# Reordering of the kernel tail: g2 row broadcast, last combine of the expert outputs, and the load of the second layernorm's gain and bias

A Trainium2 kernel in raw Bass, reviewed for correctness before it was run.

## The reference

~~~python
import jax
import jax.numpy as jnp
from jax import lax
import numpy as np
D_MODEL = 2048
BATCH = 1
SEQ = 128
DEPTH = 1
DEC_BATCH = 1
DEC_SEQ = 128
PAST_LEN = 128
GRID_W = 64
GLA_W = D_MODEL // 2
CONV_W = D_MODEL - GLA_W
GLA_HEADS = 4
DV_HEAD = GLA_W // GLA_HEADS
DK_HEAD = DV_HEAD // 2
GLA_DK = GLA_HEADS * DK_HEAD
GATE_RANK = 16
GATE_TAU = 16.0
CHUNK = 64
CONV_K = 31
N_EXPERTS = 16
N_GROUPS = 4
EXPERTS_PER_GROUP = N_EXPERTS // N_GROUPS
TOP_K = 2
MOE_FF = D_MODEL // 2
EXPERT_BLOCK = 128
DEEPNORM_ALPHA = (2 * DEPTH) ** 0.25
DEEPNORM_BETA = (8 * DEPTH) ** -0.25
EPS = 1e-5
V_START = 2 * GLA_DK
V_END = V_START + GLA_W
SPLIT_POINTS = (GLA_DK, 2 * GLA_DK, V_END, V_END + GLA_W, V_END + GLA_W + GATE_RANK, V_END + GLA_W + 2 * GATE_RANK)
IN_COLS = SPLIT_POINTS[-1] + 2 * CONV_W
kernel_name = 'hybrid_gla_conformer_moe_diffusion_step'
def _layernorm(x, g, b):
    xf = x.astype(jnp.float32)
    mu = jnp.mean(xf, axis=-1, keepdims=True)
    xc = xf - mu
    var = jnp.mean(xc * xc, axis=-1, keepdims=True)
    return (xc * lax.rsqrt(var + EPS) * g + b).astype(x.dtype)
def _pos_embed_2d(rows):
    n_freq = D_MODEL // 4
    omega = 1.0 / (10000.0 ** (jnp.arange(n_freq, dtype=jnp.float32) / n_freq))
    t = jnp.arange(rows * GRID_W)
    pr = (t // GRID_W).astype(jnp.float32)[:, None] * omega
    pc = (t % GRID_W).astype(jnp.float32)[:, None] * omega
    return jnp.concatenate([jnp.sin(pr), jnp.cos(pr), jnp.sin(pc), jnp.cos(pc)], axis=-1)
def _gla_chunk_scan(q, k, v, g, s0):
    bsz, nh, t, _ = q.shape
    n = t // CHUNK
    blk = lambda a: a.reshape(bsz, nh, n, CHUNK, a.shape[-1])
    q, k, v, g = blk(q), blk(k), blk(v), blk(g)
    b = jnp.cumsum(g, axis=3)
    b_last = b[:, :, :, -1:, :]
    q_t = q * jnp.exp(b)
    k_t = k * jnp.exp(-b)
    causal = jnp.tril(jnp.ones((CHUNK, CHUNK), dtype=bool))
    attn = jnp.where(causal, jnp.einsum('bhnid,bhnjd->bhnij', q_t, k_t), 0.0)
    o_intra = jnp.einsum('bhnij,bhnje->bhnie', attn, v)
    kv = jnp.einsum('bhnjd,bhnje->bhnde', k * jnp.exp(b_last - b), v)
    decay = jnp.exp(b_last[:, :, :, 0, :])
    def step(s, inp):
        d, u = inp
        return d[..., None] * s + u, s
    s_fin, s_start = lax.scan(step, s0, (jnp.moveaxis(decay, 2, 0), jnp.moveaxis(kv, 2, 0)))
    o_inter = jnp.einsum('bhnid,nbhde->bhnie', q_t, s_start)
    return (o_intra + o_inter).reshape(bsz, nh, t, -1), s_fin
def _gla_bidir(q, k, v, g_f, g_b, s0_f, s0_b):
    o_f, s_f = _gla_chunk_scan(q, k, v, g_f, s0_f)
    flip = lambda a: jnp.flip(a, axis=2)
    o_b, s_b = _gla_chunk_scan(flip(q), flip(k), flip(v), flip(g_b), s0_b)
    return o_f + flip(o_b), s_f, s_b
def _mixer(h, s0_f, s0_b, w_in, w_gate_up, b_gate, gla_norm_g, w_dw, b_dw, conv_ln_g, conv_ln_b, w_out):
    bsz, t, _ = h.shape
    proj = h @ w_in
    q, k, v, r, zf, zb, pw = jnp.split(proj, SPLIT_POINTS, axis=-1)
    heads = lambda a: a.reshape(bsz, t, GLA_HEADS, -1).transpose(0, 2, 1, 3).astype(jnp.float32)
    q = heads(q) * (DK_HEAD ** -0.5)
    k = heads(k)
    v = heads(v)
    g_f = heads(jax.nn.log_sigmoid((zf @ w_gate_up[0] + b_gate[0]).astype(jnp.float32)) / GATE_TAU)
    g_b = heads(jax.nn.log_sigmoid((zb @ w_gate_up[1] + b_gate[1]).astype(jnp.float32)) / GATE_TAU)
    o, s_f, s_b = _gla_bidir(q, k, v, g_f, g_b, s0_f.astype(jnp.float32), s0_b.astype(jnp.float32))
    o = o * lax.rsqrt(jnp.mean(o * o, axis=-1, keepdims=True) + EPS)
    o = o.transpose(0, 2, 1, 3).reshape(bsz, t, GLA_W) * gla_norm_g
    y_gla = (o * jax.nn.silu(r.astype(jnp.float32))).astype(h.dtype)
    u = pw[..., :CONV_W] * jax.nn.sigmoid(pw[..., CONV_W:])
    u = lax.conv_general_dilated(u, w_dw[:, None, :], window_strides=(1,),
                                 padding=((CONV_K // 2, CONV_K // 2),),
                                 dimension_numbers=('NWC', 'WIO', 'NWC'),
                                 feature_group_count=CONV_W) + b_dw
    y_conv = jax.nn.silu(_layernorm(u, conv_ln_g, conv_ln_b))
    out = jnp.concatenate([y_gla, y_conv], axis=-1) @ w_out
    return out, s_f, s_b
def _routed_experts(hf, expert_idx, gate, w_g, w_u, w_d):
    n_tok, d = hf.shape
    m = n_tok * TOP_K
    flat_e = expert_idx.reshape(-1)
    order = jnp.argsort(flat_e)
    sorted_e = flat_e[order]
    tok = (order // TOP_K).astype(jnp.int32)
    w_sorted = gate.reshape(-1)[order]
    counts = jnp.bincount(flat_e, length=N_EXPERTS)
    padded = (counts + EXPERT_BLOCK - 1) // EXPERT_BLOCK * EXPERT_BLOCK
    pad_end = jnp.cumsum(padded)
    pad_start = pad_end - padded
    start = jnp.cumsum(counts) - counts
    dest = pad_start[sorted_e] + jnp.arange(m) - start[sorted_e]
    n_blk = (m + N_EXPERTS * (EXPERT_BLOCK - 1) + EXPERT_BLOCK - 1) // EXPERT_BLOCK
    p = n_blk * EXPERT_BLOCK
    buf_tok = jnp.zeros((p,), jnp.int32).at[dest].set(tok)
    buf_w = jnp.zeros((p,), hf.dtype).at[dest].set(w_sorted.astype(hf.dtype))
    blk_e = jnp.minimum(jnp.searchsorted(pad_end, jnp.arange(n_blk) * EXPERT_BLOCK, side='right'), N_EXPERTS - 1)
    def run_block(args):
        e, idx, wt = args
        xb = hf[idx]
        hb = jax.nn.silu(xb @ w_g[e]) * (xb @ w_u[e])
        return ((hb @ w_d[e]) * wt[:, None]).astype(hf.dtype)
    out = lax.map(run_block, (blk_e, buf_tok.reshape(n_blk, EXPERT_BLOCK), buf_w.reshape(n_blk, EXPERT_BLOCK)))
    return jnp.zeros_like(hf).at[buf_tok].add(out.reshape(p, d))
def _moe(h, w_router, b_router, w_g, w_u, w_d):
    bsz, t, d = h.shape
    hf = h.reshape(-1, d)
    n_tok = hf.shape[0]
    logits = (hf @ w_router).astype(jnp.float32) + b_router
    probs = jax.nn.softmax(logits, axis=-1)
    pg = probs.reshape(n_tok, N_GROUPS, EXPERTS_PER_GROUP)
    group_score = lax.top_k(pg, TOP_K)[0].sum(axis=-1)
    g_sel = jnp.argmax(group_score, axis=-1)
    in_group = pg[jnp.arange(n_tok), g_sel]
    top_p, top_local = lax.top_k(in_group, TOP_K)
    expert_idx = (g_sel[:, None] * EXPERTS_PER_GROUP + top_local).astype(jnp.int32)
    gate = top_p / jnp.sum(top_p, axis=-1, keepdims=True)
    return _routed_experts(hf, expert_idx, gate, w_g, w_u, w_d).reshape(bsz, t, d)
def _layer(x, cond, s0_f, s0_b, w_mod, b_mod, mixer_w, ln1_g, ln1_b, ln2_g, ln2_b, moe_w):
    mod = (cond @ w_mod + b_mod)[:, None, :]
    sh1, sc1, g1, sh2, sc2, g2 = jnp.split(mod, 6, axis=-1)
    m, s_f, s_b = _mixer(x * (1 + sc1) + sh1, s0_f, s0_b, *mixer_w)
    x = _layernorm(DEEPNORM_ALPHA * x + g1 * m, ln1_g, ln1_b)
    f = _moe(x * (1 + sc2) + sh2, *moe_w)
    x = _layernorm(DEEPNORM_ALPHA * x + g2 * f, ln2_g, ln2_b)
    return x, s_f, s_b
def setup_inputs(seed: int = 0) -> dict:
    key = jax.random.key(seed)
    ks = jax.random.split(key, 32)
    nrm = lambda kk, shape, s: jax.random.normal(kk, shape, jnp.float32) * s
    x_prompt = nrm(ks[0], (BATCH, SEQ, D_MODEL), 1.0)
    x_sample = nrm(ks[1], (DEC_BATCH, DEC_SEQ, D_MODEL), 1.0)
    state_gla = nrm(ks[2], (DEC_BATCH, DEPTH, 2, GLA_HEADS, DK_HEAD, DV_HEAD), 0.5)
    c = nrm(ks[3], (DEC_BATCH, D_MODEL), 1.0)
    c_ctx = nrm(ks[4], (D_MODEL,), 1.0)
    w_mod = nrm(ks[5], (DEPTH, D_MODEL, 6 * D_MODEL), 0.5 * D_MODEL ** -0.5)
    b_mod = nrm(ks[6], (DEPTH, 6 * D_MODEL), 0.02)
    w_in = nrm(ks[7], (DEPTH, D_MODEL, IN_COLS), D_MODEL ** -0.5)
    w_in = w_in.at[:, :, V_START:V_END].multiply(DEEPNORM_BETA)
    w_gate_up = nrm(ks[8], (DEPTH, 2, GATE_RANK, GLA_DK), GATE_RANK ** -0.5)
    b_gate = nrm(ks[9], (DEPTH, 2, GLA_DK), 0.5)
    gla_norm_g = 1.0 + nrm(ks[10], (DEPTH, GLA_W), 0.05)
    w_dw = nrm(ks[11], (DEPTH, CONV_K, CONV_W), CONV_K ** -0.5)
    b_dw = nrm(ks[12], (DEPTH, CONV_W), 0.02)
    conv_ln_g = 1.0 + nrm(ks[13], (DEPTH, CONV_W), 0.05)
    conv_ln_b = nrm(ks[14], (DEPTH, CONV_W), 0.02)
    w_out = nrm(ks[15], (DEPTH, GLA_W + CONV_W, D_MODEL), DEEPNORM_BETA * (GLA_W + CONV_W) ** -0.5)
    ln1_g = 1.0 + nrm(ks[16], (DEPTH, D_MODEL), 0.05)
    ln1_b = nrm(ks[17], (DEPTH, D_MODEL), 0.02)
    ln2_g = 1.0 + nrm(ks[18], (DEPTH, D_MODEL), 0.05)
    ln2_b = nrm(ks[19], (DEPTH, D_MODEL), 0.02)
    w_router = nrm(ks[20], (D_MODEL, N_EXPERTS), D_MODEL ** -0.5)
    b_router = nrm(ks[21], (N_EXPERTS,), 0.01)
    w_e_gate = nrm(ks[22], (DEPTH, N_EXPERTS, D_MODEL, MOE_FF), D_MODEL ** -0.5)
    w_e_up = nrm(ks[23], (DEPTH, N_EXPERTS, D_MODEL, MOE_FF), D_MODEL ** -0.5)
    w_e_down = nrm(ks[24], (DEPTH, N_EXPERTS, MOE_FF, D_MODEL), DEEPNORM_BETA * MOE_FF ** -0.5)
    return {'x_prompt': x_prompt, 'x_sample': x_sample, 'state_gla': state_gla, 'c': c, 'c_ctx': c_ctx,
            'w_mod': w_mod, 'b_mod': b_mod, 'w_in': w_in, 'w_gate_up': w_gate_up, 'b_gate': b_gate,
            'gla_norm_g': gla_norm_g, 'w_dw': w_dw, 'b_dw': b_dw, 'conv_ln_g': conv_ln_g, 'conv_ln_b': conv_ln_b,
            'w_out': w_out, 'ln1_g': ln1_g, 'ln1_b': ln1_b, 'ln2_g': ln2_g, 'ln2_b': ln2_b,
            'w_router': w_router, 'b_router': b_router, 'w_e_gate': w_e_gate, 'w_e_up': w_e_up, 'w_e_down': w_e_down}
def reference(x_prompt, x_sample, state_gla, c, c_ctx, w_mod, b_mod, w_in, w_gate_up, b_gate, gla_norm_g,
              w_dw, b_dw, conv_ln_g, conv_ln_b, w_out, ln1_g, ln1_b, ln2_g, ln2_b,
              w_router, b_router, w_e_gate, w_e_up, w_e_down):
    def layer_weights(l):
        mixer_w = (w_in[l], w_gate_up[l], b_gate[l], gla_norm_g[l], w_dw[l], b_dw[l], conv_ln_g[l], conv_ln_b[l], w_out[l])
        moe_w = (w_router, b_router, w_e_gate[l], w_e_up[l], w_e_down[l])
        return mixer_w, moe_w
    cond_ctx = jax.nn.silu(c_ctx)[None, :]
    zero_state = jnp.zeros((x_prompt.shape[0], GLA_HEADS, DK_HEAD, DV_HEAD), jnp.float32)
    xp = x_prompt
    states = []
    for l in range(DEPTH):
        mixer_w, moe_w = layer_weights(l)
        xp, s_f, s_b = _layer(xp, cond_ctx, zero_state, zero_state, w_mod[l], b_mod[l], mixer_w,
                              ln1_g[l], ln1_b[l], ln2_g[l], ln2_b[l], moe_w)
        states.append(jnp.stack([s_f, s_b], axis=1))
    new_state_gla = jnp.stack(states, axis=1).astype(x_prompt.dtype)
    rows = x_sample.shape[1] // GRID_W
    cond_lat = jax.nn.silu(c)
    xs = x_sample + _pos_embed_2d(rows).astype(x_sample.dtype)
    for l in range(DEPTH):
        mixer_w, moe_w = layer_weights(l)
        xs, _, _ = _layer(xs, cond_lat, state_gla[:, l, 0], state_gla[:, l, 1], w_mod[l], b_mod[l], mixer_w,
                          ln1_g[l], ln1_b[l], ln2_g[l], ln2_b[l], moe_w)
    return (xp, xs, new_state_gla)
_drawn_inputs = setup_inputs
def setup_inputs(seed=0):
    import zlib
    import numpy as np
    out = dict(_drawn_inputs(seed))
    spreads = {}
    factors = {'state_gla': 5.958,
     'gla_norm_g': 14.95,
     'b_dw': 5.073,
     'conv_ln_g': 19.645,
     'conv_ln_b': 28.518,
     'ln2_b': 2.918,
     'b_router': 20.668}
    for name, (base, spread) in spreads.items():
        noise = np.random.default_rng([zlib.crc32(name.encode()), seed]).standard_normal(out[name].shape)
        drawn = base * np.exp(spread * noise) if base else spread * noise
        out[name] = jnp.asarray(drawn.astype(out[name].dtype))
    for name, factor in factors.items():
        out[name] = (out[name] * factor).astype(out[name].dtype)
    return out
~~~

## The kernel before

This version passed the check below.

Parts that the change does not touch are left out, as marked.

~~~python
from contextlib import ExitStack
import concourse.bass as bass
from concourse import mybir
ALU = mybir.AluOpType
ACT = mybir.ActivationFunctionType
F32 = mybir.dt.float32
I32 = mybir.dt.int32
U32 = mybir.dt.uint32
AX = mybir.AxisListType
P = 128
G = 2
D = 2048
KT = D // P
BANK = 512
NQ = D // BANK
HEADS, DK, DV = 4, 128, 256
HALF = 64
CAP = 128
BLK = 32
NBLK = CAP // BLK
GLA_W = CONV_W = 1024
CC = CONV_W // P
TAPS, PAD = 31, 15
RANK = 16
NE, NGRP, PER = 16, 4, 4
FF = 1024
FT = FF // P
EPS = 1e-5
ALPHA = 2.0 ** 0.25
TAU = 16.0
QSCALE = DK ** -0.5
SLOTS = 8
UNIT = 2048
SEG_UNITS = KT
PASS_UNITS = 8
PASSES_IN = 5
PASS_COL = (4128, 3104, 0, 1024, 2048)
Z_COL = 3072
GATE_BANKS = {1: (1, 2), 0: (2, 3)}
U_BANKS = (5, 6, 0, 5)
BACK_BANKS = ((6, 0), (1, 6))
H2T_BANKS = (0, 1, 2, 7)
STEP_UNITS = 24
PRE_UNITS = 6 * SEG_UNITS + (PASSES_IN + 2) * PASS_UNITS
MAX_EXTRA = G * P * 2 // (CAP + 1)
NSTEP = NE + MAX_EXTRA
C_ID, C_INCF, C_RESTF, C_INCB, C_RESTB, C_BEFORE, C_ONES, C_IOTA, C_SEL = [P * i for i in range(9)]
C_SUM = C_SEL + 8 * P
C_KEY = C_SUM + 2
C_J = C_KEY + 32
C_EXP = C_J + 16 * MAX_EXTRA
C_OFF = C_EXP + NSTEP + 1
C_END = C_OFF + NSTEP + 1
def hybrid_step(nc, x_prompt, x_sample, state_gla, c, c_ctx, w_mod, b_mod, w_in, w_gate_up, b_gate,
# ... lines 55 to 57 left out
    with ExitStack() as ctx:
        def sb(name, shape, dt=F32):
            return ctx.enter_context(nc.sbuf_tensor(name, shape, dt))
        def sem(name):
            return ctx.enter_context(nc.semaphore(name))
        ps = [ctx.enter_context(nc.psum_tensor(f"bank{i}", [P, BANK], F32)) for i in range(8)]
# ... lines 64 to 123 left out
        UW = P + 2 * PAD
# ... lines 125 to 130 left out
        XT = part(work, 0, KT, CAP)
# ... lines 132 to 183 left out
        x1_rdy, added, g2_ps, g2_ev, t_g2f, t_base, t_mul, t_var, t_sd, t_nrm, t_gain, out_s = [sem(n) for n in (
            "x1_ready", "all_but_last_step_added", "g2_ps", "g2_evacuated", "tail_g2_f", "tail_base", "tail_last_g2_f", "tail_var", "tail_sd", "tail_normed",
            "tail_gained", "out_done")]
        t_out = [sem("y_prompt_ready"), sem("y_sample_ready")]
# ... lines 188 to 275 left out
        def _(pool):
            for t in (condT[:, :, :], modrow[:, :, :], lnrow[:, :, :], wgu, attnT, uT):
                nc.gpsimd.memset(t, 0.0).then_inc(s_zero, 1)
            nc.gpsimd.memset(zT, 1.0).then_inc(s_zero, 1)
# ... lines 280 to 283 left out
            def add_segment(s):
                pool.wait_ge(seg_out, s - 1)
                nc.gpsimd.tensor_tensor(modrow[:, s - 2, :], modrow[:, s - 2, :], segrow, ALU.add).then_inc(seg_add, 1)
            gates(1)
            pool.wait_ge(s_bmod, 32)
# ... lines 289 to 291 left out
            pool.wait_ge(ln_v, 2)
            nc.gpsimd.memset(acc, 0.0).then_inc(st_add, 8)
            nc.gpsimd.memset(wselT, 0.0).then_inc(st_wT, 1)
            pool.wait_ge(h2_rdy, 2)
            nc.gpsimd.memset(ye, 0.0).then_inc(bk_y, 1)
            pool.wait_ge(lg_ps, 2)
            nc.gpsimd.memset(yf, 0.0).then_inc(bk_yf, 64)
            pool.wait_ge(xn_rdy, 2)
            pool.wait_ge(s_lnb, 32)
            for g in range(G):
                nc.gpsimd.tensor_tensor(xres[:, g, :], xres[:, g, :], lng, ALU.mult).then_inc(pch, 1)
            for g in range(G):
                pool.wait_ge(pch, g + 1)
                nc.gpsimd.tensor_tensor(xres[:, g, :], xres[:, g, :], lnb, ALU.add).then_inc(x1_rdy, 1)
            for g in range(G):
                pool.wait_ge(x1_rdy, g + 1)
                nc.gpsimd.tensor_scalar(xres[:, g, :], xres[:, g, :], ALPHA, None, ALU.mult).then_inc(pch, 1)
            pool.wait_ge(added, 1)
            for q in range(NQ):
                cs = slice(q * BANK, (q + 1) * BANK)
                pool.wait_ge(g2_ev, NQ + q + 1)
                nc.gpsimd.tensor_tensor(acc[:, 1, cs], acc[:, 1, cs], g2b[:, 1, cs], ALU.mult).then_inc(t_g2f, 1)
                pool.wait_ge(t_g2f, q + 1)
                pool.wait_ge(pch, 2 * G)
                nc.gpsimd.tensor_tensor(acc[:, 1, cs], acc[:, 1, cs], xres[:, 1, cs], ALU.add).then_inc(t_base, 1)
            pool.wait_ge(s_ln2, 32)
            pool.wait_ge(t_nrm, 1)
            nc.gpsimd.tensor_tensor(acc[:, 0, :], acc[:, 0, :], lng, ALU.mult).then_inc(t_gain, 1)
            pool.wait_ge(t_gain, 1)
            nc.gpsimd.tensor_tensor(acc[:, 0, :], acc[:, 0, :], lnb, ALU.add).then_inc(t_out[0], 1)
        @block.scalar
        def _(act):
# ... lines 324 to 344 left out
            for g in range(G):
                act.dma_start(modrow[g:97 + g:32, :, :], mod_rows[:, 2:6, :]).then_inc(s_bmod, 16)
            for i, w in enumerate((ln1_g, ln1_b)):
                for g in range(G):
# ... lines 349 to 356 left out
            for kt in range(KT):
                q, j = divmod(kt, NQ)
                act.wait_ge(col_rdy, q + 1)
                nc.scalar.activation(hT[:, kt, P:2 * P], hT[:, kt, P:2 * P], ACT.Identity,
# ... lines 361 to 369 left out
            act.dma_start(wr[:, :, :], w_router.rearrange("(k p) e -> p k e", p=P)).then_inc(s_wr, 16)
            act.dma_start(br[:, :], b_router.partition_broadcast(P)).then_inc(s_wr, 16)
            act.wait_ge(z_ps, 1)
            nc.scalar.copy(zT[0:32, :], ps[6][0:32, 0:256]).then_inc(z_ev, 1)
# ... lines 374 to 399 left out
            for gi, g in enumerate((1, 0)):
# ... lines 401 to 413 left out
                if g == 1:
                    for i in range(G * CC):
                        cg, cc = divmod(i, CC)
                        act.wait_ge(cT_ps, i // 4 + 1)
                        nc.scalar.activation(hT[:, CC + cc, cg * P:(cg + 1) * P], ps[1][:, (i % 4) * P:(i % 4 + 1) * P],
# ... lines 419 to 432 left out
            def broadcast(dst, place, signal):
                for g in range(G):
                    for q in range(NQ):
                        r = 32 * q + g
                        act.dma_start(dst[:, g, q * BANK:(q + 1) * BANK],
                                      modrow[r:r + 1, place, :].unsqueeze(1).broadcast_to([1, P, BANK])).then_inc(signal, 16)
            act.wait_ge(o_rdy, 8)
            act.wait_ge(cT_ps, 4)
# ... lines 441 to 448 left out
                nc.scalar.activation(small[:, 40 + g:41 + g], small[:, 37 + 2 * g:38 + 2 * g], ACT.Sqrt,
                                     bias=small[:, 63:64]).then_inc(ln_s, 1)
                for b in range(2):
                    act.wait_ge(h2T_ps, 4 * g + 2 * b + 2)
                    nc.scalar.copy(hT[:, 4 * (2 * b + 1):4 * (2 * b + 2), g * P:(g + 1) * P],
                                   ps[H2T_BANKS[2 * b + 1]][:, :].rearrange("p (k t) -> p k t", k=4)).then_inc(h2T_s, 1)
            act.wait_ge(h2_rdy, 2)
            act.dma_start(lng, ln1_g[0].partition_broadcast(P)).then_inc(s_lnb, 16)
            act.dma_start(lnb, ln1_b[0].partition_broadcast(P)).then_inc(s_lnb, 16)
            act.wait_ge(lmax, 1)
            for g in range(G):
                nc.scalar.activation(rt[:, 1, g * NE:(g + 1) * NE], rt[:, 0, g * NE:(g + 1) * NE], ACT.Exp,
                                     bias=small[:, 44 + g:45 + g], accum_out=small[:, 48 + g:49 + g]).then_inc(lexp, 1)
            def expert(t, b0):
                pass
            def blocks(t, b0, v):
                act.wait_ge(used, t * STEP_UNITS + (PRE_UNITS + 16))
                for b in range(v):
                    if b >= 2:
                        act.wait_ge(bk_h, b0 + (b - 1))
                    nc.scalar.activation(hs[:, b % 2, :], ps[b][:, 0:256], ACT.Silu).then_inc(bk_hs, 1)
                act.wait_ge(st_cmb, t * 8 + 8)
                act.wait_ge(st_wN, t + 1)
                nc.scalar.copy(wselT, wselN).then_inc(st_wT, 1)
                act.wait_ge(used, t * STEP_UNITS + (PRE_UNITS + 24))
                act.wait_ge(bk_yf, b0 * 64 + 64)
                for b in range(v):
                    nc.scalar.copy(ye[:, b, :], ps[4 + b][:, :]).then_inc(bk_y, 1)
                    act.wait_ge(bk_y, b0 + (b + 2))
                    for q in range(4):
                        act.dma_start(yf[seg_slice(b), q * BANK:(q + 1) * BANK],
                                      ye[seg_slice(q), b, :]).then_inc(bk_yf, 16)
            def full(t, b0):
                act.wait_ge(used, t * STEP_UNITS + (PRE_UNITS + 16))
                for hf in range(2):
                    if hf:
                        act.wait_ge(bk_h, b0 + 2)
                    nc.scalar.activation(hs1, ps[hf][:, :], ACT.Silu).then_inc(bk_hs, 2)
                act.wait_ge(st_cmb, t * 8 + 8)
                act.wait_ge(st_wN, t + 1)
                nc.scalar.copy(wselT, wselN).then_inc(st_wT, 1)
                act.wait_ge(used, t * STEP_UNITS + (PRE_UNITS + 24))
                for q in range(2):
                    nc.scalar.copy(yf[:, q * BANK:(q + 1) * BANK], ps[4 + q][:, :]).then_inc(bk_y, 2)
            for_steps(act, expert, blocks, full)
            act.wait_ge(x1_rdy, 2)
            act.dma_start(lng, ln2_g[0].partition_broadcast(P)).then_inc(s_ln2, 16)
            act.dma_start(lnb, ln2_b[0].partition_broadcast(P)).then_inc(s_ln2, 16)
            for j in range(G * NQ):
                g, q = divmod(j, NQ)
                act.wait_ge(g2_ps, j + 1)
                nc.scalar.copy(g2b[:, g, q * BANK:(q + 1) * BANK], ps[4 + j % 2][:, :]).then_inc(g2_ev, 1)
            for g in range(G):
                act.wait_ge(t_var, g + 1)
                nc.scalar.activation(small[:, 40 + g:41 + g], small[:, 37 + 2 * g:38 + 2 * g], ACT.Sqrt,
                                     bias=small[:, 63:64]).then_inc(t_sd, 1)
            act.wait_ge(t_out[0], 1)
            act.dma_start(y_prompt[0], acc[:, 0, :]).then_inc(out_s, 16)
            for i in range(2):
                cs = slice(i * D // 2, (i + 1) * D // 2)
                act.wait_ge(t_out[1], i + 1)
                act.dma_start(y_sample[0, :, cs], acc[:, 1, cs]).then_inc(out_s, 16)
            act.wait_ge(out_s, 48)
        @block.tensor
        def _(pe):
            n = 0
            mm = nc.tensor.matmul
            tr = nc.tensor.transpose
            def arrive():
                pe.wait_ge(slot[n % SLOTS], 16 * (n // SLOTS + 1))
            pe.wait_ge(s_const, 16)
            pe.wait_ge(s_rows, 96)
            pe.wait_ge(silu_c, 1)
            tr(ps[6][:, 0:88], rows[:, :], ident[0:88, 0:88]).then_inc(rows_ps, 1)
            pe.wait_ge(s_tap, 32)
            for cc in range(CC):
                last = tr(ps[7][:, cc * 32:cc * 32 + 32], taprow[0:32, cc * P:(cc + 1) * P], ident[0:32, 0:32])
            last.then_inc(tap_ps, 1)
            def seg_units(bank, kts):
                nonlocal n
                for kt in kts:
                    arrive()
                    for q in range(NQ):
                        last = mm(ps[bank][seg_slice(q), :], condT[:, kt, :],
                                  ring[:, n % SLOTS, q * BANK:(q + 1) * BANK], start=(kt == 0), stop=(kt == KT - 1))
                    last.then_inc(used, 1)
                    n += 1
            def first_mod(qb):
                nonlocal n
                for s in range(2):
                    if qb:
                        pe.wait_ge(part_ev, 2 * qb - 1 + s)
                    for u in range(4):
                        arrive()
                        for i in range(4):
                            last = mm(ps[4 + s][seg_slice(i), :], condT[:, 4 * u + i, :],
                                      ring[:, n % SLOTS, i * BANK:(i + 1) * BANK], start=(u == 0), stop=(u == 3))
                        last.then_inc(used, 1)
                        n += 1
            def mod_columns(qb):
                if qb:
                    pe.wait_ge(col_rdy, qb)
                for s in range(2):
                    pe.wait_ge(part_ev, 2 * qb + s + 1)
                    for j in range(NQ):
                        c0 = 8 * s + 2 * j
                        last = mm(ps[6][:, c0:c0 + 2], modpart[:, s, j * P:(j + 1) * P], const[:, C_SUM:C_SUM + 2],
                                  start=True, stop=True)
                last.then_inc(col_ps, 1)
            def wide_pass(bank, us=range(PASS_UNITS), before=None, after=None):
                nonlocal n
                for u in us:
                    arrive()
                    for i in range(2):
                        kt = 2 * u + i
                        for k in range(4):
                            if before and kt == 0:
                                before(k)
                            g, hf = divmod(k, 2)
                            last = mm(ps[bank[k]][:, :], hT[:, kt, g * P:(g + 1) * P],
                                      ring[:, n % SLOTS, i * 1024 + hf * BANK:i * 1024 + (hf + 1) * BANK],
                                      start=(kt == 0), stop=(kt == KT - 1))
# ... lines 571 to 601 left out
            for kt in range(KT):
                last = mm(ps[6][0:32, 0:256], wz[:, kt, :], hT[:, kt, :], start=(kt == 0), stop=(kt == KT - 1))
            last.then_inc(z_ps, 1)
            def gates(g, banks):
                for d in range(2):
                    mm(ps[banks[d]][:, :], zT[:, g * P:(g + 1) * P], wgu[:, d, :], start=True, stop=True).then_inc(gate_ps, 1)
            def u_transposed():
                pe.wait_ge(ev[1], 4)
                for i in range(G * CC):
                    g, cc = divmod(i, CC)
                    b = i // 4
                    if i == 12:
# ... lines 614 to 617 left out
            for p in range(1, PASSES_IN):
                def free_bank(k):
                    if p == 1 and k == 0:
                        pe.wait_ge(part_ev, 8)
                    if p == 1 and k == 2:
                        pe.wait_ge(z_ev, 1)
                    if p >= 2 and k == 0:
                        pe.wait_ge(ev[p - 2], 4)
                    if p == 2 and k == 0:
                        pe.wait_ge(gate_out, 4)
                    if p == 3 and k == 0:
                        pe.wait_ge(uT_ev, 4)
                    if p == 4 and k == 0:
                        pe.wait_ge(gate_out, 8)
                    if k == 3:
                        pe.wait_ge(ev[p - 1], 1)
                def after(u):
                    s = 2 + (p - 1) // 2
                    if u == 0 and p == 1:
                        pe.wait_ge(tap_rdy, 2)
                    if u == 0 and p == 3:
                        pe.wait_ge(seg_out, 1)
                    seg_units(7, [8 * ((p - 1) % 2) + u])
                    if p == 1 and u == 2:
                        pe.wait_ge(ev[0], 4)
                        pe.wait_ge(z_ev, 1)
                        pe.wait_ge(s_wgu, 48)
                        gates(1, GATE_BANKS[1])
                    if p == 2 and u == 1:
                        u_transposed()
                    if p == 4 and u in (1, 4):
                        g = (u - 1) // 3
                        if g == 0:
# ... lines 651 to 656 left out
                        last.then_inc(back_ps, 1)
                    if p == 3 and u == 1:
                        pe.wait_ge(ev[2], 4)
                        gates(0, GATE_BANKS[0])
# ... lines 661 to 663 left out
            def decays(gi, g):
# ... lines 665 to 671 left out
                for d in range(2):
                    for h in range(HEADS):
                        last = mm(ps[2 + d][:, h * P:(h + 1) * P], gg[:, g, d, h * P:(h + 1) * P], incl[d],
                                  start=True, stop=True)
                    last.then_inc(a_ps, 1)
                for d in range(2):
                    mm(ps[4 + d][:, :], rest[d], gg[:, g, d, :], start=True, stop=True).then_inc(a_ps, 1)
                for i in range(2):
                    for h in range(HEADS):
                        last = tr(ps[6 + i][:, h * P:(h + 1) * P], qk[:, g, i * 512 + h * P:i * 512 + (h + 1) * P], ident)
                    last.then_inc(a_ps, 1)
            def kv(g, chunk, signal):
                for d in range(2):
                    r = slice(HALF * chunk[d], HALF * chunk[d] + HALF)
                    for h in range(HEADS):
                        last = mm(ps[4 + 2 * d + h // 2][:, (h % 2) * DV:(h % 2 + 1) * DV],
                                  kdec[r, d, h * P:(h + 1) * P], vv[r, g, h * DV:(h + 1) * DV], start=True, stop=True)
                        if h % 2:
                            last.then_inc(signal, 1)
            def scores(gi, g):
                pe.wait_ge(a_rdy, 8 * (gi + 1))
                for d in range(2):
                    for h in range(HEADS):
                        last = mm(ps[2 + d][:, h * P:(h + 1) * P], kTt[:, d, h, :], qTt[:, d, h, :],
                                  start=True, stop=True)
                    last.then_inc(at_ps, 1)
                kv(g, (0, 1), kv_ps)
            def outputs(gi, g):
# ... lines 700 to 703 left out
                for h in range(HEADS):
                    o = ps[2 + h // 2][:, (h % 2) * DV:(h % 2 + 1) * DV]
                    v = vv[:, g, h * DV:(h + 1) * DV]
                    mm(o, attnT[:, 0, h, :], v, start=True, stop=False)
                    parts = [(0, 1, smid), (1, 0, smid)]
                    if g == 1:
                        parts += [(0, 0, s0), (1, 1, s0)]
                    mm(o, attnT[:, 1, h, :], v, start=False, stop=False)
                    for i, (d, ch, st) in enumerate(parts):
                        r = slice(HALF * ch, HALF * ch + HALF)
                        last = mm(o[r, :], qTt[:, d, h, r], st[:, d, h, :], start=False,
                                  stop=(i >= len(parts) - 2))
                    if h % 2:
# ... lines 717 to 745 left out
            for i in range(G * 8):
                g, kt = divmod(i, 8)
                last = tr(ps[2 + i // 4][:, (i % 4) * P:(i % 4 + 1) * P], vv[:, g, kt * P:(kt + 1) * P], ident)
                if i % 4 == 3:
# ... lines 750 to 755 left out
            for g in range(G):
                pe.wait_ge(h2_rdy, g + 1)
                for b in range(4):
                    if g:
                        pe.wait_ge((h2T_v, h2T_s)[b % 2], b // 2 + 1)
                    for i in range(4):
                        kt = 4 * b + i
                        last = tr(ps[H2T_BANKS[b]][:, i * P:(i + 1) * P], h2[:, g, kt * P:(kt + 1) * P], ident)
                    last.then_inc(h2T_ps, 1)
                seg_units(3, (range(8, 10), range(10, 11))[g])
                if g == 0:
                    pe.wait_ge(s_wr, 32)
                pe.wait_ge(h2T_v, 2 * (g + 1))
                pe.wait_ge(h2T_s, 2 * (g + 1))
                for kt in range(KT):
                    last = mm(ps[4][:, g * NE:(g + 1) * NE], hT[:, kt, g * P:(g + 1) * P], wr[:, kt, :],
                              start=(kt == 0), stop=(kt == KT - 1))
                last.then_inc(lg_ps, 1)
            seg_units(3, range(11, 16))
            pe.wait_ge(sel_rdy, 1)
            s_g = [rt[:, 8, 0:NE], rt[:, 8, NE:2 * NE]]
            mm(ps[5][:, 0:NE], before, s_g[0], start=True, stop=True)
            mm(ps[5][:, NE:2 * NE], before, s_g[1], start=True, stop=False)
            mm(ps[5][:, NE:2 * NE], ones, s_g[0], start=False, stop=True)
            mm(ps[5][:, 32:48], ones, s_g[0], start=True, stop=False)
            last = mm(ps[5][:, 32:48], ones, s_g[1], start=False, stop=True)
            last.then_inc(rk_ps, 1)
            def unit_in(t, i):
                pe.wait_ge(slot[i % SLOTS], t * 48 + 16 * (PRE_UNITS // SLOTS + i // SLOTS + 1))
            def expert(t, b0):
                pe.wait_ge(st_onehot, t * 2 + 2)
                pe.wait_ge(st_add, t * 8 + 8)
                for kt in range(KT):
                    for g in range(G):
                        last = mm(ps[kt // 4][:, (kt % 4) * P:(kt % 4 + 1) * P],
                                  h2[:, g, kt * P:(kt + 1) * P], sel[:, g, :], start=(g == 0), stop=(g == 1))
                    if kt % 4 == 3:
                        last.then_inc(st_gath, 1)
                pe.wait_ge(st_sel, t + 1)
                pe.wait_ge(bk_y, b0 + 1)
                for g in range(G):
                    last = tr(ps[4][:, g * P:(g + 1) * P], wsel[:, g, :], ident)
                last.then_inc(st_wTp, 1)
                pe.wait_ge(st_xv, t * 4 + 4)
                pe.wait_ge(st_wN, t + 1)
            def combine(t, b0, last=False):
                pe.wait_ge(bk_yf, b0 * 64 + 64)
                pe.wait_ge(bk_y, b0 + 1)
                pe.wait_ge(st_wT, t + 1)
                for j in range(8):
                    g, q = divmod(j, 4)
                    if g and last:
                        pe.wait_ge(t_mul, q + 1)
                    elif g:
                        pe.wait_ge(st_add, t * 8 + (q + 9))
                    mm(ps[q][:, :], wselT[:, g, :], yf[:, q * BANK:(q + 1) * BANK], start=True, stop=True).then_inc(st_cmb, 1)
            def blocks(t, b0, v):
                for i in range(16):
                    unit_in(t, i)
                    for k in range(2):
                        kt = 2 * (i // 2) + k
                        for b in range(v):
                            for q in range(4):
                                last = mm(ps[b][seg_slice(q), (i % 2) * 256:(i % 2 + 1) * 256], XT[:, kt, b * BLK:(b + 1) * BLK],
                                          ring[:, i % SLOTS, k * 1024 + q * 256:k * 1024 + (q + 1) * 256],
                                          start=(i == 0 and k == 0), stop=(kt == KT - 1), skip_group_check=True)
                    last.then_inc(used, 1)
                for b in range(v):
                    pe.wait_ge(bk_h, b0 + (b + 1))
                    for j in range(2):
                        last = tr(ps[4 + b][:, j * P:(j + 1) * P], hh[:, b % 2, j * P:(j + 1) * P], ident)
                    last.then_inc(bk_hTp, 1)
                combine(t, b0)
                pe.wait_ge(bk_hT, b0 + v)
                for i in range(FT):
                    unit_in(t, 16 + i)
                    for b in range(v):
                        lhsT = hTm[:, b, i % 2, BLK * (i // 2):BLK * (i // 2 + 1)]
                        for q in range(4):
                            last = mm(ps[4 + b][seg_slice(q), :], lhsT, ring[:, i, q * BANK:(q + 1) * BANK],
                                      start=(i == 0), stop=(i == FT - 1))
                    last.then_inc(used, 1)
            def full(t, b0):
                for i in range(16):
                    unit_in(t, i)
                    for k in range(2):
                        kt = 2 * (i // 2) + k
                        for hf in range(2):
                            last = mm(ps[2 * (i % 2) + hf][:, :], XT[:, kt, :],
                                      ring[:, i % SLOTS, k * 1024 + hf * BANK:k * 1024 + (hf + 1) * BANK],
                                      start=(kt == 0), stop=(kt == KT - 1))
                    last.then_inc(used, 1)
                for hf in range(2):
                    pe.wait_ge(bk_h, b0 + (2 * hf + 2))
                    for j in range(4):
                        last = tr(ps[4 + hf][:, j * P:(j + 1) * P], hh1[:, j * P:(j + 1) * P], ident)
                    last.then_inc(bk_hTp, 2)
                combine(t, b0)
                pe.wait_ge(bk_hT, b0 + 4)
                for i in range(FT):
                    unit_in(t, 16 + i)
                    for q in range(NQ):
                        last = mm(ps[4 + q][:, :], hTf[:, i, :], ring[:, i, q * BANK:(q + 1) * BANK],
                                  start=(i == 0), stop=(i == FT - 1))
                    last.then_inc(used, 1)
            pe.wait_ge(seg_dve, 2)
            for_steps(pe, expert, blocks, full)
            tl = pe.value_load(steps[0:1, 4, 0:1], min_val=NE, max_val=NSTEP)
            bl = pe.value_load(steps[0:1, 4, 1:2], min_val=NE, max_val=NBLK * NSTEP)
            pe.wait_ge(bk_y, bl + 1)
            for j in range(G * NQ):
                if j >= 2:
                    pe.wait_ge(g2_ev, j - 1)
                mm(ps[4 + j % 2][:, :], pick(j // NQ, j % NQ), modrow[:, 3, :], start=True, stop=True).then_inc(g2_ps, 1)
            pe.wait_ge(st_add, tl * 8 + 8)
            combine(tl, bl, last=True)
        @block.vector
        def _(dve):
            n = 0
            v = nc.vector
            def link(ins):
                nonlocal n
                n += 1
                ins.then_inc(dch, 1)
                dve.wait_ge(dch, n)
            link(v.memset(small[:, 63:64], EPS))
            dve.wait_ge(s_zero, 1)
            dve.wait_ge(rows_ps, 1)
            v.tensor_copy(condT[:, :, 0:2].rearrange("p k c -> p c k"),
                          ps[6][:, 0:32].rearrange("p (c k) -> p c k", c=2)).then_inc(cond_rdy, 1)
            v.tensor_copy(gcol[:, :, :], ps[6][:, 32:56].rearrange("p (a c) -> p a c", a=3)).then_inc(tap_rdy, 1)
            v.tensor_copy(bcol[:, 0], ps[6][:, 56:72].rearrange("p (a c) -> p a c", a=NQ))
            v.tensor_scalar(bcol[:, 1], ps[6][:, 72:88].rearrange("p (a c) -> p a c", a=NQ),
                            1.0, None, ALU.add).then_inc(bcol_rdy, 1)
            dve.wait_ge(bcol_rdy, 1)
            dve.wait_ge(tap_ps, 1)
            v.tensor_copy(tapT[:, :, :], ps[7][:, 0:256].rearrange("p (c k) -> p c k", c=CC)).then_inc(tap_rdy, 1)
            def parts_out(qb):
                if qb:
                    dve.wait_ge(col_ps, qb)
                for s in range(2):
                    dve.wait_ge(used, (10 * qb - 2 if qb else 0) + 4 * (s + 1))
                    v.tensor_copy(modpart[:, s, :], ps[4 + s][:, :]).then_inc(part_ev, 1)
            parts_out(0)
            for b in range(8):
                g = b // 4
                if b == 4:
                    dve.wait_ge(s_x[1], 32)
                    v.tensor_tensor(xres[:, 1, :], xres[:, 1, :], posb, ALU.add).then_inc(xpos, 1)
                dve.wait_ge(xT_ps, b + 1)
                v.tensor_copy(hT[:, 4 * (b % 4):4 * (b % 4) + 4, g * P:(g + 1) * P],
                              ps[b % 4][:, :].rearrange("p (k t) -> p k t", k=4)).then_inc(xT_ev, 1)
            dve.wait_ge(xT_ev, 8)
            for qb in range(NQ):
                if qb:
                    parts_out(qb)
                dve.wait_ge(col_ps, qb + 1)
                v.tensor_tensor(modcol[:, :, qb], ps[6][:, 0:16].rearrange("p (s j c) -> p s j c", s=2, j=NQ),
                                bcol[:, :, qb].unsqueeze(3).broadcast_to([P, 2, NQ, G]), ALU.add).then_inc(col_rdy, 1)
                dve.wait_ge(col_rdy, qb + 1)
                for j in range(NQ):
# ... lines 917 to 921 left out
            for i in range(4):
                g, hf = divmod(i, 2)
                dve.wait_ge(ev[0], i + 1)
                cs = slice(hf * BANK, (hf + 1) * BANK)
# ... lines 926 to 958 left out
            def gla(gi, g):
# ... lines 960 to 977 left out
                if g == 1:
                    dve.wait_ge(s_s0, 16)
                    dve.wait_ge(cT_ps, 4)
                    for i in range(8):
                        d, h = divmod(i, HEADS)
                        dve.wait_ge(kv_ps, i // 2 + 1)
                        v.scalar_tensor_tensor(smid[:, d, h, :], s0[:, d, h, :], decay[:, d, d, h:h + 1],
                                               ps[4 + i // 2][:, (i % 2) * DV:(i % 2 + 1) * DV],
                                               ALU.mult, ALU.add).then_inc(kv_ev, 1)
                else:
                    dve.wait_ge(kv_ev, 12)
                    for i in range(8):
                        d, h = divmod(i, HEADS)
                        dve.wait_ge(kv2_ps, i // 2 + 1)
                        v.scalar_tensor_tensor(s0[:, d, h, :], smid[:, d, h, :], decay[:, d, 1 - d, h:h + 1],
# ... lines 993 to 1000 left out
            def segment_in(s, bank, units):
                dve.wait_ge(used, units)
                v.tensor_tensor(modrow[:, s - 2, :], ps[bank][:, :], modrow[:, s - 2, :], ALU.add).then_inc(seg_dve, 1)
            dve.wait_ge(ev[4], 4)
            gla(0, 1)
# ... lines 1006 to 1008 left out
            for i in range(4):
                g, b = divmod(i, 2)
                dve.wait_ge(yT_ps, i + 1)
                v.tensor_tensor(hT[:, 4 * b:4 * b + 4, g * P:(g + 1) * P],
# ... lines 1013 to 1016 left out
            dve.wait_ge(seg_add, 2)
            link(v.scalar_tensor_tensor(lnrow[:, 1, :], modrow[:, 2, :], 1.0, lnrow[:, 1, :], ALU.add, ALU.mult))
            link(v.scalar_tensor_tensor(modrow[:, 2, :], modrow[:, 2, :], 1.0, lnrow[:, 0, :], ALU.add, ALU.mult))
            v.tensor_tensor(modrow[:, 1, :], modrow[:, 1, :], lnrow[:, 1, :], ALU.add).then_inc(row2, 1)
            dve.wait_ge(g1_in, 128)
            for p in range(2):
# ... lines 1023 to 1150 left out
            def expert(t, b0):
# ... lines 1152 to 1155 left out
                dve.wait_ge(st_wTp, t + 1)
                dve.wait_ge(st_wT, t + 1)
                v.tensor_copy(wselN, ps[4][:, 0:256].rearrange("p (g t) -> p g t", g=G)).then_inc(st_wN, 1)
                nxt = dve.value_load(steps[0:1, 0, bass.ds(t + 1, 1)], min_val=0, max_val=NE - 1)
# ... lines 1160 to 1170 left out
            def full(t, b0):
# ... lines 1172 to 1181 left out
                for q in range(2, 4):
                    v.tensor_copy(yf[:, q * BANK:(q + 1) * BANK], ps[4 + q][:, :]).then_inc(bk_yf, 128)
            def add(t):
                for j in range(8):
                    g, q = divmod(j, 4)
                    cs = slice(q * BANK, (q + 1) * BANK)
                    dve.wait_ge(st_cmb, t * 8 + (j + 1))
                    v.tensor_tensor(acc[:, g, cs], ps[q][:, :], acc[:, g, cs], ALU.add).then_inc(st_add, 1)
            def hT_out(b0, b):
                dve.wait_ge(bk_hTp, b0 + (b + 1))
# ... lines 1192 to 1196 left out
            for q in range(NQ):
                cs = slice(q * BANK, (q + 1) * BANK)
                dve.wait_ge(g2_ev, q + 1)
                link(v.tensor_tensor(acc[:, 0, cs], acc[:, 0, cs], g2b[:, 0, cs], ALU.mult))
                dve.wait_ge(pch, 2 * G)
                link(v.tensor_tensor(acc[:, 0, cs], acc[:, 0, cs], xres[:, 0, cs], ALU.add))
            tl = dve.value_load(steps[0:1, 4, 0:1], min_val=NE, max_val=NSTEP)
            for g in range(G):
                for q in range(NQ):
                    j = NQ * g + q
                    cs = slice(q * BANK, (q + 1) * BANK)
                    if g:
                        dve.wait_ge(t_base, q + 1)
                    dve.wait_ge(st_cmb, tl * 8 + (j + 1))
                    v.tensor_tensor(g2b[:, g, cs], ps[q][:, :], g2b[:, g, cs], ALU.mult).then_inc(t_mul, 1)
                    dve.wait_ge(t_mul, j + 1)
                    link(v.tensor_tensor(acc[:, g, cs], g2b[:, g, cs], acc[:, g, cs], ALU.add))
                    link(v.bn_stats(stats[:, g, q, :], acc[:, g, cs]))
                v.bn_aggr(small[:, 36 + 2 * g:38 + 2 * g], stats[:, g, :, :]).then_inc(t_var, 1)
                if g == 0:
                    dve.wait_ge(t_sd, 1)
                    link(v.reciprocal(small[:, 42:43], small[:, 40:41]))
                    v.tensor_scalar(acc[:, 0, :], acc[:, 0, :], small[:, 36:37], small[:, 42:43],
                                    ALU.subtract, ALU.mult).then_inc(t_nrm, 1)
            dve.wait_ge(s_ln2, 32)
            dve.wait_ge(t_sd, 2)
            link(v.reciprocal(small[:, 43:44], small[:, 41:42]))
# ... lines 1224 to 1228 left out
_INS = ['x_prompt', 'x_sample', 'state_gla', 'c', 'c_ctx', 'w_mod', 'b_mod', 'w_in', 'w_gate_up', 'b_gate',
        'gla_norm_g', 'w_dw', 'b_dw', 'conv_ln_g', 'conv_ln_b', 'w_out', 'ln1_g', 'ln1_b', 'ln2_g', 'ln2_b',
        'w_router', 'b_router', 'w_e_gate', 'w_e_up', 'w_e_down']
_OUTS = [((1, 128, 2048), 'float32'), ((1, 128, 2048), 'float32'), ((1, 1, 2, 4, 128, 256), 'float32')]
def _constants():
# ... lines 1234 to 1249 left out
    t[:, C_KEY:C_KEY + 32] = np.tile([4, 3, 2, 1], 8)
# ... lines 1251 to 1261 left out
def kernel(**inputs):
# ... lines 1263 to 1269 left out
    for name, a in [(n, inputs[n]) for n in _INS] + [("table", table), ("pos", pos)]:
        a = _np.ascontiguousarray(a)
        arrays[f"in_{name}_dram"] = a
        args.append(nc.dram_tensor(f"in_{name}_dram", a.shape, _mybir.dt.from_np(a.dtype), kind="ExternalInput").ap())
    for i, (shape, dtype) in enumerate(_OUTS):
        dt = _mybir.dt.from_np(_np.dtype(dtype))
        args.append(nc.dram_tensor(f"out_{i}_dram", shape, dt, kind="ExternalOutput").ap())
# ... lines 1277 to 1280 left out
~~~

## The change

The tail used to broadcast the g2 rows of both token groups before the last combine began. The tensor engine now broadcasts group 0, issues group 0's four combine matmuls at once, and only then broadcasts group 1 and combines it, so that the vector engine can start group 0's final layernorm earlier. The scalar engine copies group 0's g2 banks first and issues the ln2 gain and bias loads between the two groups. The per-matmul part of the combine becomes `combine_one`, shared by the step loop and the tail.

~~~diff
--- before.py
+++ after.py
@@ -490,13 +490,14 @@
                 act.wait_ge(used, t * STEP_UNITS + (PRE_UNITS + 24))
                 for q in range(2):
                     nc.scalar.copy(yf[:, q * BANK:(q + 1) * BANK], ps[4 + q][:, :]).then_inc(bk_y, 2)
             for_steps(act, expert, blocks, full)
-            act.wait_ge(x1_rdy, 2)
-            act.dma_start(lng, ln2_g[0].partition_broadcast(P)).then_inc(s_ln2, 16)
-            act.dma_start(lnb, ln2_b[0].partition_broadcast(P)).then_inc(s_ln2, 16)
             for j in range(G * NQ):
                 g, q = divmod(j, NQ)
+                if j == NQ:
+                    act.wait_ge(x1_rdy, 2)
+                    act.dma_start(lng, ln2_g[0].partition_broadcast(P)).then_inc(s_ln2, 16)
+                    act.dma_start(lnb, ln2_b[0].partition_broadcast(P)).then_inc(s_ln2, 16)
                 act.wait_ge(g2_ps, j + 1)
                 nc.scalar.copy(g2b[:, g, q * BANK:(q + 1) * BANK], ps[4 + j % 2][:, :]).then_inc(g2_ev, 1)
             for g in range(G):
                 act.wait_ge(t_var, g + 1)
@@ -797,19 +798,19 @@
                     last = tr(ps[4][:, g * P:(g + 1) * P], wsel[:, g, :], ident)
                 last.then_inc(st_wTp, 1)
                 pe.wait_ge(st_xv, t * 4 + 4)
                 pe.wait_ge(st_wN, t + 1)
-            def combine(t, b0, last=False):
+            def combine_one(j):
+                g, q = divmod(j, NQ)
+                mm(ps[q][:, :], wselT[:, g, :], yf[:, q * BANK:(q + 1) * BANK], start=True, stop=True).then_inc(st_cmb, 1)
+            def combine(t, b0):
                 pe.wait_ge(bk_yf, b0 * 64 + 64)
                 pe.wait_ge(bk_y, b0 + 1)
                 pe.wait_ge(st_wT, t + 1)
-                for j in range(8):
-                    g, q = divmod(j, 4)
-                    if g and last:
-                        pe.wait_ge(t_mul, q + 1)
-                    elif g:
-                        pe.wait_ge(st_add, t * 8 + (q + 9))
-                    mm(ps[q][:, :], wselT[:, g, :], yf[:, q * BANK:(q + 1) * BANK], start=True, stop=True).then_inc(st_cmb, 1)
+                for j in range(G * NQ):
+                    if j >= NQ:
+                        pe.wait_ge(st_add, t * 8 + (j + 5))
+                    combine_one(j)
             def blocks(t, b0, v):
                 for i in range(16):
                     unit_in(t, i)
                     for k in range(2):
@@ -862,14 +863,22 @@
             for_steps(pe, expert, blocks, full)
             tl = pe.value_load(steps[0:1, 4, 0:1], min_val=NE, max_val=NSTEP)
             bl = pe.value_load(steps[0:1, 4, 1:2], min_val=NE, max_val=NBLK * NSTEP)
             pe.wait_ge(bk_y, bl + 1)
-            for j in range(G * NQ):
-                if j >= 2:
-                    pe.wait_ge(g2_ev, j - 1)
-                mm(ps[4 + j % 2][:, :], pick(j // NQ, j % NQ), modrow[:, 3, :], start=True, stop=True).then_inc(g2_ps, 1)
-            pe.wait_ge(st_add, tl * 8 + 8)
-            combine(tl, bl, last=True)
+            for g in range(G):
+                for q in range(NQ):
+                    j = NQ * g + q
+                    if j >= 2:
+                        pe.wait_ge(g2_ev, j - 1)
+                    mm(ps[4 + j % 2][:, :], pick(g, q), modrow[:, 3, :], start=True, stop=True).then_inc(g2_ps, 1)
+                if g == 0:
+                    pe.wait_ge(st_add, tl * 8 + 8)
+                    pe.wait_ge(bk_yf, bl * 64 + 64)
+                    pe.wait_ge(st_wT, tl + 1)
+                for q in range(NQ):
+                    if g:
+                        pe.wait_ge(t_mul, q + 1)
+                    combine_one(NQ * g + q)
         @block.vector
         def _(dve):
             n = 0
             v = nc.vector
~~~

## The check

The check is the build for the chip, then a run in the instruction-level simulator with its race detector on. The run must end, and the outputs must be finite and agree with the reference within bounds. The ways it can end:

A. it passes
B. a data race: two accesses to the same memory (SBUF, PSUM or DRAM) that nothing orders, a PSUM bank conflict among them
C. a semaphore race: a wait that different increments can meet, or an increment or clear that is not ordered with a wait and can change what the wait sees
D. deadlock or hang: instructions wait on each other for ever, whether the build finds the cycle, the simulator stops, or the run times out
E. NaN or inf turns up in an output or on the way
F. wrong values: finite, but they differ from the reference by more than the check allows
G. a read of memory that was never written or still holds another tile's data, or an access out of bounds
H. the build refuses the kernel: no space, an operand or instruction that the hardware rules do not allow, or a check of the builder such as low-precision accumulation
I. the chip stops the program with an error

## The review, before the run

**Banks 4 and 5 (g2 broadcast).** The tensor engine writes `ps[4 + j % 2]` and the scalar engine reads it. Matmul j reuses the bank of j-2, whose copy raises `g2_ev` to j-1, and the code waits `pe.wait_ge(g2_ev, j - 1)`. The split into g and q keeps j = 0..7, so matmul 4 waits for 3 and matmul 7 for 6. The first use still follows `pe.wait_ge(bk_y, bl + 1)`, which covers the last step's reads of these banks. Safe.

**Banks 0 to 3 (last combine).** Group 0 writes them after `pe.wait_ge(st_add, tl * 8 + 8)`. The memset of `acc` gives 8 and tl steps give 8 each, so every earlier add has read its bank. Group 1 reuses bank q after `pe.wait_ge(t_mul, q + 1)`, and `t_mul` sits on the vector instruction that reads `ps[q]`. The Trainium skill's PSUM page asks for exclusion by bank, not by address. While group 0 is being multiplied out of banks 0–3, the new overlap puts g2 traffic only in banks 4 and 5.

**Operands of the combine.** The old call waited for `bk_yf`, `bk_y` and `st_wT`. The tail keeps `bl * 64 + 64` and `tl + 1`, and `bk_y` at `bl + 1` is already met above. In the step loop, `t * 8 + (j + 5)` for j = 4..7 equals the old `q + 9`. No count changes.

**Deadlock.** This is the main risk of such a reordering.
- Group 0: matmuls 0 and 1 need no copy; 2 and 3 need `g2_ev` 1 and 2. The scalar copies 0–3 need only `g2_ps`. Combines 0–3 then raise `st_cmb` to `tl*8+4`.
- The vector engine needs `g2_ev` 1..4, `pch` 4 and those `st_cmb` values. None depends on group 1.
- The scalar engine then waits `x1_rdy` 2. The Pool raises it before its own wait on `added`, with nothing from the tail behind it.
- All four group 1 broadcasts precede the first `t_mul` wait, so `g2_ps` reaches 8 and the scalar engine reaches its `t_var` wait. The vector engine's mid-tail wait on `t_sd` 1 is therefore met.
- The Pool needs `g2_ev` 5..8, then raises `t_base`; `t_mul` 1..4 releases combines 4–7. The chain closes.

**`lng` and `lnb`.** The ln2 loads overwrite rows that the Pool reads for ln1. `act.wait_ge(x1_rdy, 2)` still stands directly before them, and the second add waited for `pch` 2, so both multiplies are done. Consumers still wait `s_ln2` 32.

**`g2b`.** Group 0's copies no longer follow the `x1_rdy` wait. That wait protects `xres`, `lng` and `lnb`, all live beside `g2b` in the tail, so they cannot share its bytes. Each copy still follows `g2_ps`, hence the tensor engine's whole step loop. For group 1, the Pool reads before the vector engine overwrites, ordered by `t_base`. Group 0's product touches the other half.

**New overlap on SBUF.** The tensor engine now reads `modrow[:, 3, :]` and `pick(1, q)` while the vector engine may write `g2b[:, 0]`, `acc[:, 0]`, `stats` and `small`. An alias could hurt here, and the allocation lines are not shown. However, `acc` and `stats` were already in use while `modrow` and the constants were live, and `g2b[:, 0]` was already written beside the later broadcasts. This placement deserves the least trust.

**Semaphore ownership.** `g2_ps` and `st_cmb` rise only on the tensor engine, `g2_ev` only on scalar and `t_mul` only on vector. Each rises in program order, so no wait is ambiguous.

**Shapes, names, numerics.** `pick(g, q)` receives the same arguments as before. `combine` loses its `last` parameter and both remaining calls pass two arguments. Every matmul keeps its operands and `start=True, stop=True`; no sum changes order.

Chances: A 94%, B 2%, C 0.5%, D 1.5%, E 0.3%, F 0.7%, G 0.3%, H 0.5%, I 0.2%.

Forecast: A

## The result

The version passed the check.

## Which parts matter

Each of these was run through the same check:

- the change without its part at lines 494 to 499 (from `act.wait_ge(x1_rdy, 2)`) of the kernel before: passed the check
- the change without its part at lines 805 to 811 (from `for j in range(8):`) of the kernel before: deadlocked ("DeadlockException: Deadlock detected! / simulate(): machine quiescent with 22 timeline(s) still parked — deadlock: /   core 0 I-1050: parked on SemWait { wait: SyncWait { sync_type: semaphore, id: 200, ant_name: Some("step_combine_ps"), wait_mode: sem_ge_reg, wait_value: None, wait_reg: Some("Activation_tmp_1046") }, receive_overhead_ns: 4 }")

## Why

The change reorders work on the tensor and scalar engines but leaves every count intact.

**Banks 0–3 in the tail.** Combines 0–3 now run between the two g2 groups, behind `pe.wait_ge(st_add, tl * 8 + 8)`. The memset of `acc` gives 8 and each of tl steps gives 8, so the step loop's adds have read their banks. Combines 4–7 each wait `pe.wait_ge(t_mul, q + 1)`, and `t_mul` is raised by the vector instruction that reads `ps[q]`. Dropping the `t_mul` wait would let the tensor engine write a bank that the vector engine may still read, and dropping the `st_add` wait could, as far as the printed lines show (not run).

**Operands of the combine.** The tail no longer calls `combine`, so it must repeat its waits. It has `bk_yf` at `bl * 64 + 64` (memset 64, then 64 per block), `st_wT` at `tl + 1` (memset 1, then 1 per step), and `bk_y` at `bl + 1` above the first broadcast. Omitting `bk_yf` would let matmuls read `yf` before it is filled (not run).

**Banks 4 and 5.** `pe.wait_ge(g2_ev, j - 1)` keeps its numbers because j is rebuilt as `NQ * g + q`. Broadcasts 4–7 wait for 3–6, and the scalar engine still counts copies 1–8.

**No cycle in the tail.** On the vector engine the group 0 products come first, then its wait on `t_sd` 1, then group 1. The scalar engine raises `t_sd` only after all eight g2 copies, so those copies must not depend on anything behind that wait. They do not: the tensor engine issues all group 1 broadcasts before its first `t_mul` wait, and it waits only for `t_mul` 1–4, which group 0 raises. A wait on `t_mul` 5 placed before those broadcasts would close a cycle through `t_sd` (not run).

**The ln2 loads.** `act.wait_ge(x1_rdy, 2)` still stands directly before the two loads. The Pool raises `x1_rdy` before its own `pool.wait_ge(added, 1)`. The run with the loads left at their old place passed, so the check accepts either place.

**The rewritten `combine` body.** This is the part that the runs show to be necessary. The change removes the parameter `last`. With the old loop body kept, `if g and last:` still finds a name, because the enclosing tensor function assigns `last` for its own instructions, for example `last = mm(ps[5][:, 32:48], ones, s_g[1], start=False, stop=True)` before the step loop. If that object counts as true, which the deadlock agrees with, every call takes the tail's branch.

The order then is this. The tensor engine's `combine` in the step loop comes first; the vector engine raises `t_mul` only after its step loop. In the first such call the tensor engine issues combines 0–3 and stops at `t_mul` 1. The scalar engine waits in the same step for `st_cmb` at `t * 8 + 8`, which is short by four. The vector engine waits for the fifth combine in `add` and never reaches the tail. The tool names an Activation register wait on "step_combine_ps", which fits the scalar engine's wait.

The new body reads no `last`: it waits `st_add` at `t * 8 + (j + 5)`, equal to the old `q + 9` for j = 4 to 7.

**Not settled.** Only one of the 22 parked timelines is printed, so the tensor engine's place is read from the code. The allocations of `g2b`, `modrow` and `acc` are not printed; that no bytes are shared under the new overlap rests on the passing run with the race detector.

## On a chip

A simulator pass does not show whether starting group 0 earlier shortens the run on a chip; no timing is shown. The new overlap puts g2 traffic in banks 4 and 5 while group 0 is read from banks 0–3, which the code keeps apart as the Trainium skill's PSUM page asks, but no chip run is shown.

## The review in hindsight

The forecast was right. The deciding step was the deadlock walk: "All four group 1 broadcasts precede the first `t_mul` wait, so `g2_ps` reaches 8 and the scalar engine reaches its `t_var` wait", together with the count that `t * 8 + (j + 5)` equals the old `q + 9`. Both can be read off the changed lines. The review was also right that the ln2 loads keep their guard; the run with them at the old place passed too.

One check was too narrow. The review closed the lost parameter with "`combine` loses its `last` parameter and both remaining calls pass two arguments". That looks only at the callers. The body matters as well, because the enclosing function assigns its own `last`, so a leftover read would build without complaint. The run that kept the old body deadlocked. The new body does not read the name, so the conclusion stands, but the review did not say so.

Its least trusted place, aliasing under the new overlap, produced no fault in the run.

## What to carry to other kernels

When a parameter is removed from a nested function, check every read of that name in the body and not only the calls: a variable of the same name in the enclosing function can take its place silently, as the deadlocked run indicates. When a shared helper is taken apart so that one caller interleaves other work, list each wait the helper made and find it again in that caller. Then walk each engine's order to see that no moved wait stands ahead of an instruction on which its own release depends.
